# A change to a kernel

A Trainium2 kernel in raw Bass. Each change is traced through the code before it is run; then its result is given, and at the end why.

## The inputs

From the reference program:

~~~python
D_MODEL = 1024
BATCH = 1
SEQ = 256
DEPTH = 2
GRID_W = 64
CTX_LEN = 256
HEAD_DIM = 64
A_Q_HEADS = 8
A_KV_HEADS = 2
B_Q_HEADS = 8
B_KV_HEADS = 2
C_HEADS = 16
Q_BLOCK = 128
WINDOW = 128
NA_ROWS = 8
NA_COLS = 16
ROPE_THETA = 10000.0
D_FF = 2816
N_EXPERTS = 8
TOP_K = 2
D_FF_EXPERT = 3584
N_MOD = 6
EPS = 1e-6
NEG_INF = -1e30
ATTN_SCALE = HEAD_DIM ** -0.5
kernel_name = 'hybrid_dit_prefix_block'
_drawn_inputs = setup_inputs
def setup_inputs(seed: int = 0) -> dict:
    key = jax.random.key(seed)
    keys = iter(jax.random.split(key, 64))
    ne, no = (DEPTH + 1) // 2, DEPTH // 2
    in_even = (A_Q_HEADS + 2 * A_KV_HEADS + B_Q_HEADS + 2 * B_KV_HEADS) * HEAD_DIM
    mix_even = (A_Q_HEADS + B_Q_HEADS) * HEAD_DIM
    mix_odd = C_HEADS * HEAD_DIM
    def normal(shape, scale):
        return scale * jax.random.normal(next(keys), shape, jnp.float32)
    def gain(shape):
        return 1.0 + normal(shape, 0.05)
    return {
        'x': normal((BATCH, SEQ, D_MODEL), 1.0),
        'c': normal((BATCH, D_MODEL), 1.0),
        'ctx': normal((BATCH, CTX_LEN, D_MODEL), 1.0),
        'c_ctx': normal((D_MODEL,), 1.0),
        'e_w_mod': normal((ne, D_MODEL, N_MOD * D_MODEL), D_MODEL ** -0.5),
        'e_b_mod': normal((ne, N_MOD * D_MODEL), 0.02),
        'e_g_pre_mix': gain((ne, D_MODEL)),
        'e_g_post_mix': gain((ne, D_MODEL)),
        'e_g_pre_ffn': gain((ne, D_MODEL)),
        'e_g_post_ffn': gain((ne, D_MODEL)),
        'e_w_in': normal((ne, D_MODEL, in_even), D_MODEL ** -0.5),
        'e_w_out': normal((ne, mix_even, D_MODEL), mix_even ** -0.5),
        'e_g_q': gain((ne, HEAD_DIM)),
        'e_g_k': gain((ne, HEAD_DIM)),
        'e_sink': normal((ne, B_Q_HEADS), 0.5),
        'e_w_gate': normal((ne, D_MODEL, D_FF), D_MODEL ** -0.5),
        'e_w_up': normal((ne, D_MODEL, D_FF), D_MODEL ** -0.5),
        'e_w_down': normal((ne, D_FF, D_MODEL), D_FF ** -0.5),
        'o_w_mod': normal((no, D_MODEL, N_MOD * D_MODEL), D_MODEL ** -0.5),
        'o_b_mod': normal((no, N_MOD * D_MODEL), 0.02),
        'o_g_pre_mix': gain((no, D_MODEL)),
        'o_g_post_mix': gain((no, D_MODEL)),
        'o_g_pre_ffn': gain((no, D_MODEL)),
        'o_g_post_ffn': gain((no, D_MODEL)),
        'o_w_in': normal((no, D_MODEL, 3 * mix_odd), D_MODEL ** -0.5),
        'o_w_out': normal((no, mix_odd, D_MODEL), mix_odd ** -0.5),
        'o_rpb': normal((no, C_HEADS, 2 * NA_ROWS - 1, 2 * NA_COLS - 1), 0.1),
        'o_w_router': normal((no, D_MODEL, N_EXPERTS), D_MODEL ** -0.5),
        'o_w_gate': normal((no, N_EXPERTS, D_MODEL, D_FF_EXPERT), D_MODEL ** -0.5),
        'o_w_up': normal((no, N_EXPERTS, D_MODEL, D_FF_EXPERT), D_MODEL ** -0.5),
        'o_w_down': normal((no, N_EXPERTS, D_FF_EXPERT, D_MODEL), D_FF_EXPERT ** -0.5),
    }
def setup_inputs(seed=0):
    import zlib
    import numpy as np
    out = dict(_drawn_inputs(seed))
    spreads = {}
    factors = {'e_g_q': 8.0, 'e_g_k': 4.078, 'e_sink': 8.0, 'o_g_post_ffn': 2.94, 'o_rpb': 3.788}
    for name, (base, spread) in spreads.items():
        noise = np.random.default_rng([zlib.crc32(name.encode()), seed]).standard_normal(out[name].shape)
        drawn = base * np.exp(spread * noise) if base else spread * noise
        out[name] = __import__('jax').numpy.asarray(drawn.astype(out[name].dtype))
    for name, factor in factors.items():
        out[name] = (out[name] * factor).astype(out[name].dtype)
    return out
~~~

## The kernel

This version passes the check below. Parts that the changes do not touch are left out, as marked.

~~~python
from contextlib import ExitStack
import concourse.bass as bass
from concourse import mybir
import numpy as np
P = 128
D = 1024
KD = D // P
SEQ = 256
CTX = 256
TILES = (SEQ + CTX) // P
LAT_TILES = SEQ // P
GRID_W = 64
# ... lines 13 to 16 left out
D_FFE = 3584
EXPERTS = 8
# ... lines 19 to 32 left out
N = 512
SLOT = 4 * N
RAW = 6
SPLIT = 3
FFC = 256
CHUNKS_E = D_FF // FFC
CHUNKS_O = D_FFE // FFC
ITEM_SLOTS = 3 * CHUNKS_O
ITEM_COLS = 12
PER_MOD = 2 * (N_MOD * D // N)
# ... lines 43 to 50 left out
MOE_S = WOUT1_S + 4
# ... lines 52 to 82 left out
    first = np.clip(qc - NA_COLS // 2, 0, GRID_W - NA_COLS)
# ... lines 84 to 88 left out
class Chain:
    def __init__(self, eng, sem):
        self.eng, self.sem, self.n = eng, sem, 0
    def add(self, ins):
        ins.then_inc(self.sem, 1)
        self.n = self.n + 1
    def wait(self):
        self.eng.wait_ge(self.sem, self.n)
def build(nc, a):
    with ExitStack() as ctx:
# ... lines 99 to 104 left out
        raw = sb("raw", [P, RAW, SLOT])
# ... lines 106 to 109 left out
        hh = sb("hh", [P, KD, N], F32R)
        hl = sb("hl", [P, KD, N], F32R)
# ... lines 112 to 132 left out
        with ExitStack() as even:
# ... lines 134 to 137 left out
            with ExitStack() as s:
                qkv = sb("qkv", [P, TILES, QKV_E], F32, s)
                qk_t = sb("qk_t", [P, 10, N], F32, s)
                mod_row = sb("mod_row", [P, 2, N], F32, s)
            with ExitStack() as s:
# ... lines 143 to 145 left out
                f_silu = sb("f_silu", [P, 2, FFC], F32, s)
                f_h = sb("f_h", [P, 2, FFC], F32, s)
                f_hth = sb("f_hth", [P, 2, 2, 2 * P], F32R, s)
                f_htl = sb("f_htl", [P, 2, 2, 2 * P], F32R, s)
        with ExitStack() as s:
            o_q = sb("o_q", [P, 8, SEQ], F32, s)
            o_k = sb("o_k", [P, 8, N], F32, s)
            o_v = sb("o_v", [P, TILES, D], F32, s)
            o_bias = sb("o_bias", [P, 4, SEQ], F32, s)
            o_p = sb("o_p", [P, 2, 2, N], F32, s)
            o_pt = sb("o_pt", [P, 2, 2, N], F32, s)
        with ExitStack() as s:
            m_gate = sb("m_gate", [P, 1, D], F32, s)
            m_tmp = sb("m_tmp", [P, 2, D], F32, s)
            m_mod = sb("m_mod", [P, 2, KD, P], F32, s)
            m_acc = sb("m_acc", [P, 2, D], F32, s)
            h_hi = sb("h_hi", [P, 2, D], F32R, s)
            h_lo = sb("h_lo", [P, 2, D], F32R, s)
            m_silu = sb("m_silu", [P, 1, FFC], F32, s)
            m_h = sb("m_h", [P, 1, FFC], F32, s)
            m_hth = sb("m_hth", [P, 2, 2, P], F32R, s)
            m_htl = sb("m_htl", [P, 2, 2, P], F32R, s)
            m_y = m_tmp[:, 0, :]
            pick = sb("pick", [P, 2, P], F32R, s)
            put = sb("put", [P, 2, P], F32, s)
            put_t = sb("put_t", [P, 2, P], F32, s)
# ... lines 172 to 182 left out
        ps = ctx.enter_context(nc.psum_tensor("ps", [P, 8, N], F32))
# ... lines 184 to 189 left out
        raw_landed = [sem(f"raw_landed{i}") for i in range(RAW)]
        hi_ready, lo_ready, slot_used = (sem(n) for n in ("hi_ready", "lo_ready", "slot_used"))
        mods = [sems(f"mod{i}", "bc_hi bc_lo row turned taken") for i in range(2)]
        act_chain, dve_chain = sem("act_chain"), sem("dve_chain")
# ... lines 194 to 197 left out
        resids = [sems(f"resid{i}", "root x") for i in range(5)]
        gemms = [sems(f"gemm{i}", "act dve") for i in range(2)]
        ffns = [sems(f"ffn{i}", "silu h t hi lo") for i in range(3)]
# ... lines 201 to 204 left out
        route_ready, pick_ready, gathered, ht_hi, ht_lo = (sem(n) for n in
                                                           ("route_ready", "pick_ready", "gathered", "ht_hi", "ht_lo"))
        put_ready, put_turned, put_t_ready, y_copied, scattered = (
            sem(n) for n in ("put_ready", "put_turned", "put_t_ready", "y_copied", "scattered"))
        acc_added = [sem(f"acc_added{t}") for t in range(2)]
        out_stored = sem("out_stored")
        def used(s, turns=0):
            return slot_used, turns * RAW + s + 1
        even_plan = {"groups": 2 * TILES, "even": True}
        odd_plan = {"groups": 4, "even": False}
        qkv_p = [[qkv[:, b, i * GROUP_E:i * GROUP_E + N] for i in range(2)] for b in range(2)]
        qkv_pt = [[qkv[:, 2 + b, i * GROUP_E:i * GROUP_E + N] for i in range(2)] for b in range(2)]
        def qkv_parts(n, t):
# ... lines 218 to 222 left out
            if n == 1:
                return [(qkv[:, t, N:GROUP_E], src[:, 0:256]),
# ... lines 225 to 227 left out
        def nkeys(plan, g):
            return N if not plan["even"] or g // 2 < LAT_TILES else CTX
# ... lines 230 to 237 left out
        def attention_act(act, s, plan, p, pt, mod_copy, split_to):
            pairs = 4 * plan["groups"]
            for at in range(pairs + 6):
# ... lines 241 to 253 left out
                if 1 <= at <= pairs:
                    n = nkeys(plan, (at - 1) // 4)
                    act.wait_ge(s["t"], at)
                    act.activation(buf(pt, (at - 1) % 2, 0)[:, 0:n], ps[:, 4, 0:n], ACT.Copy).then_inc(s["pta"], 1)
# ... lines 258 to 262 left out
                for half in range(2):
                    last = at - 4 - half
                    if last >= 0 and last % 8 == 7 and last < pairs:
                        t = last // 8
                        act.wait_ge(s["ot"], 2 * t + half + 1)
                        act.activation(hh[:, 4 * half:4 * half + 4, t * P:(t + 1) * P],
                                       ps[:, 7, :].rearrange("p (k n) -> p k n", n=P), ACT.Copy).then_inc(s["oth"], 1)
        block = ctx.enter_context(nc.Block())
        @block.sync
        def _(sp):
# ... lines 273 to 282 left out
            def fill(s, pairs, turns=0):
                before = s - RAW
                if before >= 0:
                    sp.wait_ge(lo_ready, turns * RAW + before + 1)
                for dst, src in pairs:
                    sp.dma_start(dst, src).then_inc(raw_landed[s % RAW], 16)
            def fill_projection(s, w, n, half):
                dst = raw[:, s % RAW, :].rearrange("p (k n) -> p k n", n=N)
                src = w.rearrange("o (k p) n -> p (o k) n", p=P)[:, 4 * half:4 * half + 4, n * N:(n + 1) * N]
                fill(s, [(dst[:, 0:2], src[:, 0:2]), (dst[:, 2:4], src[:, 2:4])])
            def fill_all(first, w, chunks):
                for n in range(chunks):
                    for half in range(2):
                        fill_projection(first + 2 * n + half, w, n, half)
            def swiglu_stream(first, chunks, wg, wu, wd, expert_k, expert_b, item_turns):
                def gu(s, kk, turns, j):
                    for half in range(2):
                        dst = raw[:, (s + half) % RAW, :].rearrange("p (k n) -> p k n", n=N)
                        k0 = bass.ds(expert_k + 4 * half, 4)
                        c0 = bass.ds(j * 2 * FFC + kk * FFC, FFC)
                        fill(s + half, [(dst[:, :, 0:FFC], wg[:, k0, c0]), (dst[:, :, FFC:N], wu[:, k0, c0])], turns)
                def down(s, kk, turns, j):
                    dst = raw[:, s % RAW, :].rearrange("p (b n) -> p b n", n=D)
                    b0 = expert_b + j * 4 + 2 * kk
                    fill(s, [(dst[:, b:b + 1], wd[:, bass.ds(b0 + b, 1)]) for b in range(2)], turns)
                gu(first, 0, item_turns, 0)
# ... lines 309 to 311 left out
                body(1, item_turns, 0)
                with sp.Fori(0, (chunks - 2) // 2) as j:
                    body(2, item_turns + j, j)
                    body(3, item_turns + j, j)
                if chunks % 2:
                    body(chunks - 1, item_turns, 0)
                down(first + 3 * chunks - 1, chunks - 1, item_turns, 0)
# ... lines 319 to 330 left out
            turns_per_item = ITEM_SLOTS // RAW
            with sp.Fori(0, EXPERTS - 1) as i:
                swiglu_stream(MOE_S, CHUNKS_O, og, ou, od, i * KD, i * (D_FFE // P), i * turns_per_item)
            sp.wait_ge(route_ready, 1)
            n_items = sp.value_load(table[0:1, ITEM_COLS:ITEM_COLS + 1], min_val=EXPERTS, max_val=EXPERTS + 3)
            with sp.Fori(EXPERTS - 1, n_items) as i:
                e = sp.value_load(table[0:1, bass.ds(i, 1)], min_val=0, max_val=EXPERTS - 1)
                swiglu_stream(MOE_S, CHUNKS_O, og, ou, od, e * KD, e * (D_FFE // P), i * turns_per_item)
            for ahead in range(2):
                dst = raw[:, (MOE_S + ahead) % RAW, :].rearrange("p (k n) -> p k n", n=N)
                fill(MOE_S + ahead, [(dst[:, 0:2], og[:, 0:2, 0:N]), (dst[:, 2:4], og[:, 2:4, 0:N])], n_items * turns_per_item)
            sp.wait_ge(resids[4]["x"], 2)
# ... lines 343 to 384 left out
        def _(act):
            chain = Chain(act, act_chain)
            ahead = [0]
            def hi(s, turns=0):
                act.wait_ge(raw_landed[s % RAW], turns * 32 + 32 * (s // RAW + 1))
                if s >= SPLIT:
                    act.wait_ge(*used(s - SPLIT, turns))
                act.activation(whi[:, s % SPLIT, :], raw[:, s % RAW, :], ACT.Copy).then_inc(hi_ready, 1)
# ... lines 393 to 396 left out
            def spread_conditioning(m):
                act.activation(hh[:, :, 3 * P:4 * P].rearrange("p k (j n) -> p k j n", j=2),
                               silu_c[:].unsqueeze(3).to_broadcast([P, KD, 2, P // 2]), ACT.Copy).then_inc(m["bc_hi"], 1)
            def mod_copy(m, layer, n, bank):
# ... lines 401 to 403 left out
                act.activation(mod_row[:, n % 2, :], ps[:, bank, :], ACT.Copy).then_inc(m["row"], 1)
            def norm(m, tiles, junk, mod_tile, dst=None):
                for i, t in enumerate(tiles):
                    if i:
                        chain.wait()
                    chain.add(act.activation(junk, x_tile(t), ACT.Square, accum_out=ssq[:, i:i + 1]))
                chain.wait()
                act.activation(root[:, 0:len(tiles)], ssq[:, 0:len(tiles)], ACT.Sqrt, scale=1.0 / D,
                               bias=eps[:, 0:1]).then_inc(m["root"], 1)
                for i, t in enumerate(tiles):
                    if dst is None:
                        act.wait_ge(m["t1"], i + 1)
                        act.activation(hh[:, :, i * P:(i + 1) * P], mod_tile[:, i % 2], ACT.Copy).then_inc(m["hi"], 1)
                    else:
                        act.wait_ge(router["back"], i + 1)
                        act.activation(dst[:, i, :], ps[:, 2 + 2 * i:4 + 2 * i, :].rearrange("p b n -> p (b n)"),
                                       ACT.Copy).then_inc(m["hi"], 1)
            def gate(g, dst, n, bank=6):
                for j in range(n):
                    act.wait_ge(g["bc"], j + 1)
                    act.activation(dst[:, j, :], ps[:, bank - 2 * j:bank + 2 - 2 * j, :].rearrange("p b n -> p (b n)"),
                                   ACT.Copy).then_inc(g["sb"], 1)
            def resid(r, tiles, y_ready, y_of, junk):
                for i, t in enumerate(tiles):
                    act.wait_ge(*y_ready(i))
                    if i >= 1:
                        act.wait_ge(r["x"], i)
                    chain.add(act.activation(junk[:, i % 2, :], y_of(i), ACT.Square, accum_out=ssq[:, i:i + 1]))
                    chain.wait()
                    act.activation(root[:, i:i + 1], ssq[:, i:i + 1], ACT.Sqrt, scale=1.0 / D,
                                   bias=eps[:, 0:1]).then_inc(r["root"], 1)
            def swiglu(f, first, m_tiles, silu, hth):
                def silu_chunk(kk, turns):
                    act.wait_ge(*used(first + (3 * kk if kk else 1), turns))
                    act.activation(silu[:], ps[:, 0:m_tiles, 0:FFC], ACT.Silu).then_inc(f["silu"], 1)
                def turned(kk, turns):
                    act.wait_ge(f["t"], turns * 2 + kk + 1)
                    cols = 2 * m_tiles * P
                    act.activation(hth[:, kk % 2].rearrange("p b n -> p (b n)"), ps[:, m_tiles, 0:cols],
                                   ACT.Copy).then_inc(f["hi"], 1)
                def body(kk, turns):
                    if kk:
                        hi(first + 3 * kk + 1, turns)
                    hi(first + 3 * kk + 2, turns)
                    silu_chunk(kk, turns)
# ... lines 449 to 460 stand in the diff
                if chunks % 2:
                    body(chunks - 1, item_turns)
                hi(first + 3 * chunks + 1, item_turns)
            act.wait_ge(st["vt"], 2)
            act.activation(silu_c[:], ps[:, 0, 80:96].rearrange("p (j k) -> p k j", j=2), ACT.Silu).then_inc(st["silu_c"], 1)
            act.wait_ge(st["silu_c"], 1)
            spread_conditioning(mods[0])
            for n in range(PER_MOD // 2):
                split_to(M0_S + 2 * n + 3)
                mod_copy(mods[0], 0, n, n % 2)
                split_to(M0_S + 2 * n + 4)
            act.wait_ge(x_loaded, 32)
            act.wait_ge(st["pool"], 3)
            norm(norms[0], range(TILES), o_sb[:], f_mod)
            for n in range(3):
                split_to(WIN0_S + 2 * n + 3)
                for t in range(2):
                    act.wait_ge(*used(WIN0_S + 2 * n + 1))
                    for dst, src in qkv_parts(n, t):
                        ins = act.activation(dst, src, ACT.Copy)
                    ins.then_inc(gemms[0]["act"], 1)
# ... lines 482 to 488 left out
            for i in range(0, 10, 2):
                act.wait_ge(qk["t"], i + 1)
                act.activation(qk_t[:, i, :], ps[:, 1 + i % 6, :], ACT.Copy,
# ... lines 492 to 495 left out
            resid(resids[0], range(TILES), lambda i: used(WOUT0_S + 3), lambda i: ps[:, 2 * i:2 * i + 2, :].rearrange("p b n -> p (b n)"), f_tmp)
            for n, (first, tiles) in enumerate(((FFA_S, (0, 1)), (FFB_S, (2, 3)))):
                act.wait_ge(resids[n]["x"], 4 if n == 0 else 2)
                norm(norms[1 + n], tiles, f_tmp[:, 0, :], f_mod)
                gate(gates[1 + n], f_gate, 1)
                swiglu_all(ffns[n], first, 2, CHUNKS_E, f_silu, f_hth, 0)
                ahead[0] = first + 3 * CHUNKS_E + 2
                resid(resids[1 + n], tiles, lambda i, first=first: used(first + 3 * CHUNKS_E - 1),
                      lambda i: ps[:, 3 + 2 * i:5 + 2 * i, :].rearrange("p b n -> p (b n)"), f_tmp)
            act.wait_ge(resids[2]["x"], 2)
            norm(norms[3], range(TILES), f_tmp[:, 0, :], f_mod)
            for n in range(6):
                split_to(WIN1_S + 2 * n + 3)
                for b in range(2):
                    act.wait_ge(*used(WIN1_S + 2 * n + 1))
                    src = ps[:, (n % 2) * 4 + b, :]
                    if n < 2:
                        ins = act.activation(o_q[:, 4 * n + b, :], src[:, 0:SEQ], ACT.Copy, scale=SCALE)
                    elif n < 4:
                        ins = act.activation(o_k[:, 4 * (n - 2) + b, :], src, ACT.Copy)
                    else:
                        ins = act.activation(o_v[:, b, (n - 4) * N:(n - 3) * N], src, ACT.Copy)
                    ins.then_inc(gemms[1]["act"], 1)
                split_to(WIN1_S + 2 * n + 4)
            attention_act(act, attns[1], odd_plan, o_p, o_pt, mod_copy, split_to)
            gate(gates[3], m_gate, 1)
            split_to(WOUT1_S + 5)
            resid(resids[3], (0, 1), lambda i: used(WOUT1_S + 3), lambda i: ps[:, 2 * i:2 * i + 2, :].rearrange("p b n -> p (b n)"), m_tmp)
            act.wait_ge(resids[3]["x"], 2)
            norm(norms[4], (0, 1), m_tmp[:, 0, :], m_mod, h_hi)
            gate(gates[4], m_gate, 1, 0)
            act.wait_ge(router["exp"], 1)
            act.activation(gw[:, :, 1:2], gw[:, :, 0:1], ACT.Exp).then_inc(router["ex"], 1)
            def ht(i):
# ... lines 530 to 535 stand in the diff
                def put_turn():
# ... lines 537 to 546 stand in the diff
            ahead = [0]
            def lo(s, turns=0):
                dve.wait_ge(hi_ready, turns * RAW + s + 1)
                dve.tensor_tensor(wlo[:, s % SPLIT, :], raw[:, s % RAW, :], whi[:, s % SPLIT, :].bitcast(F32),
                                  ALU.subtract).then_inc(lo_ready, 1)
            def split_to(s):
                while ahead[0] <= s:
                    lo(ahead[0])
                    ahead[0] += 1
            def spread_conditioning(m):
                dve.wait_ge(m["bc_hi"], 1)
                v = [b[:, :, 3 * P:4 * P].rearrange("p k (j n) -> p k j n", j=2) for b in (hl, hh)]
                for j in range(2):
                    ins = dve.tensor_tensor(v[0][:, :, j], silu_c[:, :, j].unsqueeze(2).to_broadcast([P, KD, P // 2]),
                                            v[1][:, :, j].bitcast(F32), ALU.subtract)
                ins.then_inc(m["bc_lo"], 1)
            def mod_take(m, layer, n, bank):
                dve.wait_ge(m["turned"], n + 1)
                src = ps[:, bank, :].rearrange("p (b x) -> p b x", x=P)[:, :, 0:P:P // 2]
                dve.tensor_tensor(mod[:, layer, 4 * n:4 * n + 4, :], src,
                                  vt[:, layer, 4 * n:4 * n + 4].unsqueeze(2).to_broadcast([P, 4, 2]), ALU.add).then_inc(m["taken"], 1)
            def coefficients(layer, ready):
# ... lines 569 to 576 left out
            def norm(m, tiles, layer, which, xn, mod_tile, coef, banks, dst=None):
                dve.wait_ge(m["root"], 1)
                chain.add(dve.reciprocal(rstd[:, 0:len(tiles)], root[:, 0:len(tiles)]))
                chain.wait()
# ... lines 581 to 585 left out
                def modulate(i, t):
                    j = 0 if t < LAT_TILES else 1
                    dve.wait_ge(m["xt"], i + 1)
                    if i >= 2:
                        if dst is None:
# ... lines 591 to 598 left out
                def split(i):
                    dve.wait_ge(m["hi"], i + 1)
                    if dst is None:
# ... lines 602 to 608 left out
                for i, t in enumerate(tiles):
# ... lines 610 to 612 left out
                    if dst is None:
                        split(i)
                if dst is not None:
                    for i in range(n):
                        split(i)
            def resid(r, tiles, g, y_of, gate_tile, tmp):
                for i, t in enumerate(tiles):
                    dve.wait_ge(r["root"], i + 1)
                    chain.add(dve.reciprocal(rstd[:, i:i + 1], root[:, i:i + 1]))
                    chain.wait()
                    j = 0 if len(tiles) == 2 or t < LAT_TILES else 1
                    dve.wait_ge(g["sb"], j + 1)
                    chain.add(dve.scalar_tensor_tensor(tmp[:, i % 2, :], y_of(i), rstd[:, i:i + 1], gate_tile[:, j, :],
                                                       ALU.mult, ALU.mult))
                    chain.wait()
                    dve.tensor_tensor(x_tile(t), x_tile(t), tmp[:, i % 2, :], ALU.add).then_inc(r["x"], 1)
            def swiglu_body(f, first, m_tiles, silu, h, hth, htl):
                def body(kk, turns):
# ... lines 631 to 633 left out
                    dve.wait_ge(f["silu"], turns * 2 + kk + 1)
                    dve.tensor_tensor(h[:], silu[:], ps[:, 0:m_tiles, FFC:N], ALU.mult).then_inc(f["h"], 1)
                    lo(first + 3 * kk + 3, turns)
                    dve.wait_ge(f["hi"], turns * 2 + kk + 1)
                    cols = 2 * m_tiles * P
                    dve.tensor_tensor(htl[:, kk % 2].rearrange("p b n -> p (b n)"), ps[:, m_tiles, 0:cols],
                                      hth[:, kk % 2].rearrange("p b n -> p (b n)").bitcast(F32),
                                      ALU.subtract).then_inc(f["lo"], 1)
                return body
            def swiglu_all(f, first, m_tiles, chunks, silu, h, hth, htl, item_turns, in_head=None):
                body = swiglu_body(f, first, m_tiles, silu, h, hth, htl)
                body(0, item_turns)
                if in_head is not None:
                    in_head()
                body(1, item_turns)
                with dve.Fori(0, (chunks - 2) // 2) as j:
                    body(2, item_turns + j)
                    body(3, item_turns + j)
                if chunks % 2:
                    body(chunks - 1, item_turns)
                lo(first + 3 * chunks + 1, item_turns)
            def attention(s, plan, p, pt):
                pairs = 4 * plan["groups"]
                for at in range(pairs + 6):
                    if at < pairs:
# ... lines 659 to 663 left out
                        if has_sink(plan, g):
                            chain.add(ins)
                            chain.wait()
                            chain.add(dve.tensor_tensor(nm, nm, neg_sink[:, h:h + 2], ALU.min))
                            chain.wait()
# ... lines 669 to 675 left out
                    if last >= 0 and last % 4 == 3 and last < pairs:
# ... lines 677 to 679 left out
                        if has_sink(plan, g):
                            chain.add(dve.tensor_tensor(total, total, sink_exp[:, g % 2, :], ALU.add))
                            chain.wait()
# ... lines 683 to 686 left out
                        chain.wait()
                        dve.tensor_tensor(o_sb[:, (g % 2) * N:(g % 2 + 1) * N].rearrange("p (h d) -> p h d", d=DH),
# ... lines 689 to 736 left out
            chain.wait()
# ... lines 738 to 744 left out
            for t in range(TILES):
                v = qkv[:, t, 0:QK_E].rearrange("p (h d) -> p h d", d=DH)
                chain.wait()
                chain.add(dve.tensor_tensor(v, v, qk_inv[:, 10 * t:10 * t + 10].unsqueeze(2).to_broadcast([P, 10, DH]), ALU.mult))
                chain.wait()
# ... lines 750 to 756 left out
                chain.wait()
                for g in range(2 if t < LAT_TILES else 0):
# ... lines 759 to 765 left out
                    chain.wait()
# ... lines 767 to 782 left out
            resid(resids[0], range(TILES), gates[0], lambda i: ps[:, 2 * i:2 * i + 2, :].rearrange("p b n -> p (b n)"),
                  f_gate, f_tmp)
            for n, (first, tiles) in enumerate(((FFA_S, (0, 1)), (FFB_S, (2, 3)))):
                norm(norms[1 + n], tiles, 0, 1, f_tmp, f_mod, st["coef0"], (0, 2))
                swiglu_all(ffns[n], first, 2, CHUNKS_E, f_silu, f_h, f_hth, f_htl, 0)
                ahead[0] = first + 3 * CHUNKS_E + 2
                resid(resids[1 + n], tiles, gates[1 + n], lambda i: ps[:, 3 + 2 * i:5 + 2 * i, :].rearrange("p b n -> p (b n)"),
                      f_gate, f_tmp)
            norm(norms[3], range(TILES), 1, 0, f_tmp, f_mod, st["coef1"], (0, 2))
            for n in range(6):
                split_to(WIN1_S + 2 * n + 3)
                for b in range(2, 4):
# ... lines 795 to 800 left out
                    else:
                        ins = dve.tensor_copy(o_v[:, b, (n - 4) * N:(n - 3) * N], src)
# ... lines 803 to 806 left out
            resid(resids[3], (0, 1), gates[3], lambda i: ps[:, 2 * i:2 * i + 2, :].rearrange("p b n -> p (b n)"),
                  m_gate, m_tmp)
            norm(norms[4], (0, 1), 1, 1, m_tmp, m_mod, st["coef1"], (0, 0), (h_hi, h_lo))
# ... lines 810 to 812 left out
            chain.wait()
            for t in range(2):
                chain.add(dve.max(top[:, t, :], logits[:, t, :]))
            chain.wait()
# ... lines 817 to 819 left out
            chain.wait()
# ... lines 821 to 823 left out
            chain.wait()
            chain.add(dve.reciprocal(gw[:, :, 2:3], gw[:, :, 2:3]))
            chain.wait()
            chain.add(dve.tensor_tensor(gw[:, :, 3:4], gw[:, :, 1:2], gw[:, :, 2:3], ALU.mult))
            for t in range(2):
                chain.add(dve.tensor_scalar(hot[:, t, 0, :], e8, top_f[:, t, 0:1], None, ALU.is_equal))
                chain.wait()
# ... lines 831 to 833 left out
                chain.wait()
# ... lines 835 to 840 left out
            chain.wait()
            chain.add(dve.tensor_scalar(over[:, 0, 4:12], ps[:, 6, 32:40], float(P), None, ALU.is_gt))
            for step in range(3):
                chain.wait()
                d = 1 << step
                chain.add(dve.tensor_tensor(over[:, step + 1, 4:12], over[:, step, 4:12], over[:, step, 4 - d:12 - d], ALU.add))
            for j in range(4):
                chain.wait()
                chain.add(dve.scalar_tensor_tensor(over_hot[:, j, :], over[:, 3, 4:12], float(j + 1), over[:, 0, 4:12],
                                                   ALU.is_equal, ALU.mult))
                chain.wait()
                chain.add(dve.tensor_tensor(over_tmp[:], items[:, :, 0:EXPERTS],
                                            over_hot[:, j, :].unsqueeze(1).to_broadcast([P, 7, EXPERTS]), ALU.mult))
                chain.wait()
                chain.add(dve.tensor_reduce(items[:, :, EXPERTS + j], over_tmp[:], AX_X, ALU.add))
            chain.wait()
            chain.add(dve.tensor_scalar(items[:, 0:2, EXPERTS:ITEM_COLS], items[:, 0:2, EXPERTS:ITEM_COLS], float(P), None,
                                        ALU.subtract))
            chain.add(dve.tensor_copy(table[0:1, 0:ITEM_COLS], items[0:1, 6, :]))
            dve.tensor_scalar(table[0:1, ITEM_COLS:ITEM_COLS + 1], over[0:1, 3, 11:12], float(EXPERTS), None,
                              ALU.add).then_inc(route_ready, 1)
            iota = const[:, C_IOTA:C_TRI]
            def make_pick(i):
                for t in range(2):
                    ins = dve.tensor_scalar(pick[:, t, :], iota, items[:, t, bass.ds(i, 1)], items[:, 2 + t, bass.ds(i, 1)],
                                            ALU.is_equal, ALU.mult)
                    ins.then_inc(pick_ready, 1)
            def ht(i):
                dve.wait_ge(ht_hi, i + 1)
                dve.tensor_copy(hl[:, :, 0:P], ps[:, 6:8, :].rearrange("p b (k n) -> p (b k) n", n=P)).then_inc(ht_lo, 1)
            make_pick(0)
            dve.wait_ge(gathered, 1)
            ht(0)
# ... lines 874 to 892 stand in the diff
            def use(s, turns=0):
                pe.wait_ge(lo_ready, turns * RAW + s + 1)
            def product(out, lhs, rhs, start, stop):
                (lh, ll), (rh, rl) = lhs, rhs
                pe.matmul(out, lh, rh, start=start, stop=False)
                pe.matmul(out, ll, rh, start=False, stop=False)
                return pe.matmul(out, lh, rl, start=False, stop=stop)
            def both(s, a0, a1):
                q = s % SPLIT
                return whi[:, q, a0:a1], wlo[:, q, a0:a1]
            def tokens(k, a0, a1):
                return hh[:, k, a0:a1], hl[:, k, a0:a1]
            def mod_rows(first, n, bank):
                for half in range(2):
                    s = first + 2 * n + half
                    use(s)
                    for kk in range(4):
                        k = 4 * half + kk
                        ins = product(ps[:, bank, :], tokens(k, 3 * P, 4 * P), both(s, kk * N, (kk + 1) * N),
                                      k == 0, k == KD - 1)
                    ins.then_inc(slot_used, 1)
            def mod_turn(m, n, bank):
# ... lines 915 to 927 left out
                        ins = pe.transpose(ps[:, banks[i % 2] + k // 4, (k % 4) * P:(k % 4 + 1) * P],
                                           xn[:, i % 2, k * P:(k + 1) * P], ident)
                    ins.then_inc(m["xt"], 1)
            def broadcast_gate(g, layer, which, streams, bank=6):
                for n, j in enumerate(streams):
                    for k in range(KD):
                        ins = pe.matmul(ps[:, bank - 2 * n + k // 4, (k % 4) * P:(k % 4 + 1) * P],
                                        coef_g[:, layer, which, k, j:j + 1].to_broadcast([P, P]), ident,
                                        start=True, stop=True)
                    ins.then_inc(g["bc"], 1)
            def project(first, chunks, tiles, bank_of, before=None, tile_ready=None):
                for n in range(chunks):
                    if before is not None:
                        before(n)
                    for half in range(2):
                        s = first + 2 * n + half
                        use(s)
                        for t in tiles:
                            if tile_ready is not None and n == 0 and half == 0:
                                pe.wait_ge(tile_ready, t + 1)
                            for kk in range(4):
                                k = 4 * half + kk
# ... lines 950 to 956 stand in the diff
                        use(s, turns)
                        for m in range(m_tiles):
                            for k4 in range(4):
                                k = 4 * half + k4
                                ins = product(ps[:, m, :], tokens(k, m * P, (m + 1) * P), both(s, k4 * N, (k4 + 1) * N),
                                              k == 0, k == KD - 1)
                        ins.then_inc(slot_used, 1)
                def turn(kk, turns):
                    pe.wait_ge(f["h"], turns * 2 + kk + 1)
                    for b in range(2):
                        for m in range(m_tiles):
                            c0 = (b * m_tiles + m) * P
                            ins = pe.transpose(ps[:, m_tiles, c0:c0 + P], h[:, m, b * P:(b + 1) * P], ident)
                    ins.then_inc(f["t"], 1)
                def down(kk, s, turns, start=False, stop=False):
                    use(s, turns)
                    pe.wait_ge(f["hi"], turns * 2 + kk + 1)
                    pe.wait_ge(f["lo"], turns * 2 + kk + 1)
                    for m in range(m_tiles):
                        for nh in range(2):
                            for b in range(2):
                                ins = product(ps[:, y_bank + 2 * m + nh, :],
                                              (hth[:, kk % 2, b, m * P:(m + 1) * P], htl[:, kk % 2, b, m * P:(m + 1) * P]),
                                              both(s, b * D + nh * N, b * D + (nh + 1) * N),
                                              start and b == 0, stop and b == 1)
                    ins.then_inc(slot_used, 1)
                def body(kk, turns):
                    gate_up(kk, turns)
# ... lines 985 to 999 stand in the diff
                def scores(at):
                    g = at // 4
                    if at >= 2:
                        pe.wait_ge(s["p"], at - 1)
                    for i in range(2):
                        h = 2 * (at % 4) + i
                        out = ps[:, 2 * (at % 2) + i, 0:nkeys(plan, g)]
                        t = g // 2
                        if plan["even"]:
                            half, col, key0 = h // 4, 5 * (g % 2), 0 if t < LAT_TILES else SEQ
                            rows = slice(DH * half, DH * (half + 1))
                            masked = g % 2 == 1 and t < LAT_TILES
                            ins = pe.matmul(out, qk_t[rows, col + h % 4, t * P:(t + 1) * P], qk_t[rows, col + 4, key0:N],
                                            start=True, stop=not masked)
                            if masked:
                                c0 = (1 - t) * P
                                ins = pe.matmul(out[:, c0:c0 + P], ident, const[:, C_WIN + t * P:C_WIN + (t + 1) * P],
                                                start=False, stop=True)
                        else:
                            h += 8 * (g % 2)
                            rows = slice(DH * (h % 2), DH * (h % 2 + 1))
# ... lines 1021 to 1129 left out
            for n, (first, stream) in enumerate(((FFA_S, 0), (FFB_S, 1))):
# ... lines 1131 to 1134 left out
                swiglu(ffns[n], first, 2, CHUNKS_E, f_h, f_hth, f_htl, 3)
            norm(norms[3], TILES, (0, 2), f_tmp)
            pe.wait_ge(norms[3]["lo"], TILES)
            for n in range(6):
# ... lines 1139 to 1141 left out
                for half in range(2):
                    s = WIN1_S + 2 * n + half
                    use(s)
                    for b in range(4):
                        for kk in range(4):
                            k = 4 * half + kk
                            out = ps[:, (n % 2) * 4 + b, :]
                            if n < 4:
                                width = SEQ if n < 2 else N
                                ins = product(out[:, 0:width], both(s, kk * N + b * P, kk * N + (b + 1) * P),
                                              tokens(k, 0, width), k == 0, k == KD - 1)
                            else:
                                ins = product(out, tokens(k, b * P, (b + 1) * P), both(s, kk * N, (kk + 1) * N),
# ... lines 1155 to 1162 left out
            norm(m, 2, (0, 0), m_tmp)
# ... lines 1164 to 1170 left out
                for k in range(KD):
                    ins = pe.transpose(ps[:, 2 + 2 * i + k // 4, (k % 4) * P:(k % 4 + 1) * P], m_mod[:, i, k, :], ident)
                ins.then_inc(router["back"], 1)
            broadcast_gate(gates[4], 1, 1, (0,), 0)
            pe.wait_ge(router["sel"], 2)
            tri = const[:, C_TRI:C_E8]
            sel = [items[:, 2 + t, 0:EXPERTS] for t in range(2)]
            pe.matmul(ps[:, 6, 16:24], tri, sel[0], start=True, stop=True)
            pe.matmul(ps[:, 6, 24:32], ones[:], sel[0], start=True, stop=False)
            pe.matmul(ps[:, 6, 24:32], tri, sel[1], start=False, stop=True)
            pe.matmul(ps[:, 6, 32:40], ones[:], sel[0], start=True, stop=False)
            pe.matmul(ps[:, 6, 32:40], ones[:], sel[1], start=False, stop=True).then_inc(router["rank"], 1)
            def gather(i):
                pe.wait_ge(pick_ready, i * 2 + 2)
                for part, src in enumerate((h_hi, h_lo)):
                    for k in range(KD):
                        for t in range(2):
                            ins = pe.matmul(ps[:, 4 + 2 * part + k // 4, (k % 4) * P:(k % 4 + 1) * P],
                                            src[:, t, k * P:(k + 1) * P], pick[:, t, :], start=(t == 0), stop=(t == 1))
                ins.then_inc(gathered, 1)
            pe.wait_ge(m["lo"], 2)
            gather(0)
# ... lines 1193 to 1216 stand in the diff
        "o_w_gate", "o_w_up", "o_w_down"]
def kernel(**inputs):
    import concourse.bacc as _bacc
    from concourse.bass_utils import run_bass_kernel_spmd as _run
    nc = _bacc.Bacc("TRN2", target_bir_lowering=False, num_devices=1)
    arrays, args = {}, {}
    given = {name: np.ascontiguousarray(inputs[name]) for name in _INS}
    given["constants"] = shape_constants()
    for name, x in given.items():
        arrays[f"in_{name}"] = x
        args[name] = nc.dram_tensor(f"in_{name}", x.shape, mybir.dt.from_np(x.dtype), kind="ExternalInput").ap()
    args["out"] = nc.dram_tensor("out_0", (1, SEQ, D), F32, kind="ExternalOutput").ap()
    build(nc, args)
    r = _run(nc, [arrays], core_ids=[0])
    return r.results[0]["out_0"]
~~~

## The check

Each version is built for the chip and then run in the instruction-level simulator with its race detector on. The run must end, and the outputs must be finite and agree with the reference within bounds. A version can fail by a data race, a semaphore race, a deadlock, NaN or inf, wrong values, a read of memory that it has not written, or a refusal by the build. The simulator fills memory that was never written with NaN and refuses most reads of bytes that still belong to an earlier tile. The race detector takes semaphore waits and drains, with what follows from them, as order. Queue order serves between TensorE's matmuls and transposes, except in the row-tile case below; on another engine it does not order a compute instruction's write after an earlier compute instruction's read, whatever the distance. It also counts as data races, when nothing orders them, two engines on one PSUM bank and 32-partition quadrant, reads included; two matmuls from different row tiles of one tiling mode into one bank and quadrant; and two Pool instructions in which different Q7 cores both read or both write the same 16 partitions, the cores being counted from each operand's start partition. A wait on an engine's compute instruction covers its earlier compute instructions. Most reads of SBUF or PSUM bytes last written under another tensor's name are refused, padding included.

## Change 1, to the kernel above

~~~diff
--- before.py
+++ after.py
@@ -449,12 +449,12 @@
                     hi(first + 3 * kk + 3, turns)
                     turned(kk, turns)
                 return body
-            def swiglu_all(f, first, m_tiles, chunks, silu, hth, item_turns, in_head=None):
+            def swiglu_all(f, first, m_tiles, chunks, silu, hth, item_turns, after_second=None):
                 body = swiglu(f, first, m_tiles, silu, hth)
                 body(0, item_turns)
-                if in_head is not None:
-                    in_head()
                 body(1, item_turns)
+                if after_second is not None:
+                    after_second()
                 with act.Fori(0, (chunks - 2) // 2) as j:
                     body(2, item_turns + j)
                     body(3, item_turns + j)
@@ -530,6 +530,11 @@
                 act.wait_ge(gathered, i + 1)
                 act.activation(hh[:, :, 0:P], ps[:, 4:6, :].rearrange("p b (k n) -> p (b k) n", n=P), ACT.Copy).then_inc(ht_hi, 1)
             ht(0)
+            act.wait_ge(acc_added[0], 1)
+            act.activation(m_y, m_acc[:, 0, :], ACT.Copy).then_inc(y_copied, 1)
+            act.activation(put_t[:].rearrange("p t n -> p (t n)"), m_acc[:, 0, 0:2 * P], ACT.Copy).then_inc(put_t_ready, 1)
+            chain.add(act.activation(m_silu[:], m_acc[:, 0:1, 0:FFC], ACT.Silu))
+            chain.wait()
             act.wait_ge(route_ready, 1)
             n_items = act.value_load(table[0:1, ITEM_COLS:ITEM_COLS + 1], min_val=EXPERTS, max_val=EXPERTS + 3)
             with act.Fori(0, n_items) as i:
@@ -537,10 +542,10 @@
                     act.wait_ge(put_turned, i + 1)
                     act.activation(put_t[:].rearrange("p t n -> p (t n)"), ps[:, 4, 0:2 * P], ACT.Copy).then_inc(put_t_ready, 1)
                 swiglu_all(ffns[2], MOE_S, 1, CHUNKS_O, m_silu, m_hth, i * (ITEM_SLOTS // RAW), put_turn)
+                ht(i + 1)
                 act.wait_ge(*used(MOE_S + ITEM_SLOTS - 1, i * (ITEM_SLOTS // RAW)))
                 act.activation(m_y, ps[:, 2:4, :].rearrange("p b n -> p (b n)"), ACT.Copy).then_inc(y_copied, 1)
-                ht(i + 1)
-            resid(resids[4], (0, 1), lambda i: (acc_added[1], n_items + 1), lambda i: m_acc[:, i, :], m_tmp)
+            resid(resids[4], (0, 1), lambda i: (acc_added[1], n_items + 2), lambda i: m_acc[:, i, :], m_tmp)
         @block.vector
         def _(dve):
             chain = Chain(dve, dve_chain)
@@ -874,19 +879,22 @@
             for t in range(2):
                 dve.memset(m_acc[:, t, :], 0.0).then_inc(acc_added[t], 1)
             n_items = dve.value_load(table[0:1, ITEM_COLS:ITEM_COLS + 1], min_val=EXPERTS, max_val=EXPERTS + 3)
+            def add_scattered(i):
+                for t in range(2):
+                    dve.wait_ge(scattered, i * 2 + t + 1)
+                    dve.wait_ge(acc_added[t], i + 1)
+                    dve.tensor_tensor(m_acc[:, t, :], m_acc[:, t, :], ps[:, 4 + 2 * t:6 + 2 * t, :].rearrange("p b n -> p (b n)"),
+                                      ALU.add).then_inc(acc_added[t], 1)
             with dve.Fori(0, n_items) as i:
-                def make_put():
+                def in_head():
+                    add_scattered(i)
                     for t in range(2):
                         dve.tensor_scalar(put[:, t, :], iota, items[:, t, bass.ds(i, 1)], items[:, 4 + t, bass.ds(i, 1)],
                                           ALU.is_equal, ALU.mult).then_inc(put_ready, 1)
                     make_pick(i + 1)
-                swiglu_all(ffns[2], MOE_S, 1, CHUNKS_O, m_silu, m_h, m_hth, m_htl, i * (ITEM_SLOTS // RAW), make_put)
+                swiglu_all(ffns[2], MOE_S, 1, CHUNKS_O, m_silu, m_h, m_hth, m_htl, i * (ITEM_SLOTS // RAW), in_head)
                 ht(i + 1)
-                for t in range(2):
-                    dve.wait_ge(scattered, i * 2 + t + 1)
-                    dve.wait_ge(acc_added[t], i + 1)
-                    dve.tensor_tensor(m_acc[:, t, :], m_acc[:, t, :], ps[:, 2 * t:2 * t + 2, :].rearrange("p b n -> p (b n)"),
-                                      ALU.add).then_inc(acc_added[t], 1)
+            add_scattered(n_items)
             resid(resids[4], (0, 1), gates[4], lambda i: m_acc[:, i, :], m_gate, m_tmp)
         @block.tensor
         def _(pe):
@@ -950,7 +958,8 @@
                                 ins = product(ps[:, bank_of(n, t), :], tokens(k, t * P, (t + 1) * P),
                                               both(s, kk * N, (kk + 1) * N), k == 0, k == KD - 1)
                         ins.then_inc(slot_used, 1)
-            def swiglu(f, first, m_tiles, chunks, h, hth, htl, y_bank, item_turns=0, in_head=None, y_free=None):
+            def swiglu(f, first, m_tiles, chunks, h, hth, htl, y_bank, item_turns=0, after_first=None, after_second=None,
+                       before_last=None):
                 def gate_up(kk, turns):
                     for half in range(2):
                         s = first + (3 * kk - 1 if kk else 0) + half
@@ -985,15 +994,19 @@
                     down(kk - 1, first + 3 * kk + 1, turns, start=(kk == 1))
                     turn(kk, turns)
                 gate_up(0, item_turns)
+                if after_first is not None:
+                    after_first()
                 turn(0, item_turns)
-                if in_head is not None:
-                    in_head()
                 body(1, item_turns)
+                if after_second is not None:
+                    after_second()
                 with pe.Fori(0, (chunks - 2) // 2) as j:
                     body(2, item_turns + j)
                     body(3, item_turns + j)
                 if chunks % 2:
                     body(chunks - 1, item_turns)
+                if before_last is not None:
+                    before_last()
                 down(chunks - 1, first + 3 * chunks - 1, item_turns, stop=True)
             def attention(s, plan, p, pt):
                 pairs = 4 * plan["groups"]
@@ -1193,24 +1206,31 @@
             pe.wait_ge(gates[4]["sb"], 1)
             pe.wait_ge(route_ready, 1)
             n_items = pe.value_load(table[0:1, ITEM_COLS:ITEM_COLS + 1], min_val=EXPERTS, max_val=EXPERTS + 3)
+            def scatter(i):
+                pe.wait_ge(y_copied, i + 1)
+                pe.wait_ge(put_t_ready, i + 1)
+                for t in range(2):
+                    for nh in range(2):
+                        ins = pe.matmul(ps[:, 4 + 2 * t + nh, :], put_t[:, t, :], m_y[:, nh * N:(nh + 1) * N], start=True, stop=True)
+                    ins.then_inc(scattered, 1)
             with pe.Fori(0, n_items) as i:
                 pe.wait_ge(ht_hi, i + 1)
                 pe.wait_ge(ht_lo, i + 1)
-                pe.wait_ge(acc_added[0], i + 1)
                 def turn_put():
                     pe.wait_ge(put_ready, i * 2 + 2)
+                    pe.wait_ge(acc_added[0], i + 2)
                     for t in range(2):
                         ins = pe.transpose(ps[:, 4, t * P:(t + 1) * P], put[:, t, :], ident)
                     ins.then_inc(put_turned, 1)
-                    pe.wait_ge(acc_added[1], i + 1)
-                swiglu(ffns[2], MOE_S, 1, CHUNKS_O, m_h, m_hth, m_htl, 2, i * (ITEM_SLOTS // RAW), turn_put)
-                pe.wait_ge(put_t_ready, i + 1)
-                gather(i + 1)
-                pe.wait_ge(y_copied, i + 1)
-                for t in range(2):
-                    for nh in range(2):
-                        ins = pe.matmul(ps[:, 2 * t + nh, :], put_t[:, t, :], m_y[:, nh * N:(nh + 1) * N], start=True, stop=True)
-                    ins.then_inc(scattered, 1)
+                def gather_next():
+                    pe.wait_ge(acc_added[1], i + 2)
+                    pe.wait_ge(put_t_ready, i + 2)
+                    gather(i + 1)
+                swiglu(ffns[2], MOE_S, 1, CHUNKS_O, m_h, m_hth, m_htl, 2, i * (ITEM_SLOTS // RAW),
+                       lambda: scatter(i), turn_put, gather_next)
+            pe.wait_ge(ht_hi, n_items + 1)
+            pe.wait_ge(ht_lo, n_items + 1)
+            scatter(n_items)
 _INS = ["x", "c", "ctx", "c_ctx", "e_w_mod", "e_b_mod", "e_g_pre_mix", "e_g_post_mix", "e_g_pre_ffn", "e_g_post_ffn",
         "e_w_in", "e_w_out", "e_g_q", "e_g_k", "e_sink", "e_w_gate", "e_w_up", "e_w_down", "o_w_mod", "o_b_mod",
         "o_g_pre_mix", "o_g_post_mix", "o_g_pre_ffn", "o_g_post_ffn", "o_w_in", "o_w_out", "o_rpb", "o_w_router",
~~~

### Trace

1. The diff, in order.
   - ACT `swiglu_all`: the hook moves from after `body(0)` to after `body(1)`.
   - ACT prologue: after `ht(0)`, a wait on `acc_added[0]`, then three activations from `m_acc` into `m_y`, `put_t` and `m_silu`.
   - ACT item loop: `ht(i + 1)` goes before the `m_y` copy, and the `resid` threshold becomes `n_items + 2`.
   - DVE: `add_scattered(i)` reads banks 4 to 7 and runs in the item's head, with one more call after the loop.
   - PE `swiglu`: three hooks; `y_free` goes.
   - PE item loop: scatter(i) writes banks 4 to 7 after `gate_up(0)`, `turn_put` comes after `body(1)`, the gather before the last `down`, and `scatter(n_items)` after the loop.

2. Arguments. The call passes `m_h, m_hth, m_htl, 2, i * 7`, then scatter, `turn_put` and `gather_next`, which match `after_first, after_second, before_last`. The two FF calls stop at `y_bank` 3. No printed line of `swiglu` uses `y_free`.

3. Are the prologue's operands written and shaped right? `m_acc[:, 0, :]` is memset under its own name, with `acc_added[0]` at 1. `m_y` is `m_tmp[:, 0, :]`, 1024 columns on both sides; `put_t` takes 256 from 256; `m_silu` is [128,1,256] from [128,1,256]. All are SBUF to SBUF on ScalarE, so the operands are legal.

4. Does the write of `m_y` hit an older reader of `m_tmp`? PE transposes read `m_tmp` in `norm`, before `gather(0)` on its queue. `ht(0)` on ACT waits `gathered` 1, which covers them. DVE's earlier uses are covered by `acc_added[0]`. ACT's own Square into `m_tmp[:, 0, :]` fed the root, which DVE waited on before producing what PE transposed, so that is ordered too.

5. ACT's three reads of `m_acc` against DVE's first add into it. `add_scattered(0)` waits `scattered` 1. PE's scatter(0) waited `y_copied` 1 and `put_t_ready` 1, covering the first two reads. The third is the Silu read, after both. It is followed by `chain.wait()`, and DVE's `body(0)` has waited `f["silu"]`, which ACT raises only after that wait. The read is ordered. The same wait orders the dummy `m_silu` write before `silu_chunk(0)`.

6. Counts, item 0.
   - Start: `y_copied` 1, `put_t_ready` 1, `acc_added` 1 and 1.
   - scatter(0) needs 1 and 1, multiplies zeros by zeros, and takes `scattered` to 2.
   - DVE waits `scattered` 1 and 2 with `acc_added[t]` 1, adds zero, and raises both to 2.
   - `turn_put` waits `put_ready` 2 and `acc_added[0]` 2; `put_turned` becomes 1.
   - ACT's `put_turn` waits 1, so `put_t_ready` becomes 2.
   - `gather_next` waits `acc_added[1]` 2, `put_t_ready` 2, `pick_ready` 4. `make_pick(0)` and `make_pick(1)` give 4.
   - The `m_y` copy takes `y_copied` to 2.

7. Counts, item 5 and the end. scatter(5) waits 6 and 6: one from the prologue plus items 0 to 4, so it pairs item 4's `y` with item 4's `put_t`. `turn_put` waits `acc_added[0]` 7: memset plus adds 0 to 5. With `n_items` = 11, after the loop scatter(11) waits 12 and 12, present from prologue plus items 0 to 10. DVE waits `scattered` 23 and 24; twelve scatters give 24. `acc_added[1]` ends at 13, and `resid` waits `n_items + 2` = 13. Every item is added once. `make_pick(11)` reads column 11 of 12, in range.

8. PSUM banks 4 to 7. Gather writes all four; ACT `ht` reads 4 and 5, DVE `ht` reads 6 and 7. PE waits `ht_hi` and `ht_lo` at i+1 before the item, so scatter(i) finds them free. DVE reads 4 and 5 after `scattered` 2i+1 while PE may write 6 and 7: different banks. `turn_put` writes bank 4 only, after the add of t=0. ACT reads bank 4 and raises `put_t_ready` i+2, which the gather waits for, with `acc_added[1]` for 6 and 7. The final scatter is preceded by `ht_hi` and `ht_lo` at n+1. No two engines meet in one bank, the collision the Trainium skill's PSUM page describes.

9. Banks 2 and 3. `down(0)` of item i writes them in `body(1)`. ACT's copy of item i-1 reads them and raises `y_copied` to i+1, which scatter(i), earlier on the PE queue, waits for. For item 0, the norm's readers are closed by `pe.wait_ge(m["lo"], 2)`. Banks 0 and 1: `turn` waited `f["h"]`, and the last `down` waited `hi` and `lo`, so the next item's `gate_up(0)` and `turn(0)` are clear.

10. Does the early `ht(i + 1)` overwrite tokens still in use? It writes `hh[:, :, 0:P]` after `gathered` i+2. All 14 `gate_up` calls precede that gather on PE, and a wait covers earlier instructions. The last `down` reads only `m_hth`, `m_htl` and the weights. `hl` is written after `ht_hi`, so it follows transitively.

11. Reused SBUF. The `m_y` copy of item i waits for the item's last `slot_used`, after scatter(i)'s read. `put_t` is rewritten after `put_turned` i+1, and scatter(i) precedes the transposes. `put` and `pick` are rewritten on DVE after `scattered` 2i+2; the transposes of item i-1 and gather(i) precede that scatter on PE. `resid` puts junk in `m_tmp` only after `acc_added[1]` reaches n+2, hence after the last scatter read.

12. Can the queues lock? PE at scatter(i) wants ACT's `m_y` copy of item i-1, which ACT issues before the new item's first `hi`. `gate_up(0)` uses slots first and first+1, converted by the previous item's tail. Gather before the last `down` needs only in-head work of DVE and ACT. ACT's tail `hi(first+43)` waits used of first+40, which `down(12)` frees before the gather. ACT then waits `gathered`, then the last `down`, whose slot first+41 was already converted in `body(13)`. PE's `turn(0)` waits `f["h"]`, and DVE has no wait on the scatter before that. ACT's `put_turn` after `turned(1)` matches PE's `turn_put` after `turn(1)`, and DVE's `in_head` precedes its `body(1)`, so its increments come first. No cycle appears.

13. Semaphore meeting: `y_copied` and `put_t_ready` are raised by ACT only, `acc_added` by DVE only, `scattered` by PE only, each in queue order. No wait can be met by a foreign increment.

14. Weighing: no fault was found. The riskiest new access is DVE's first add into `m_acc[:, 0, :]` against ACT's Silu read of it, closed by `chain.wait()` and DVE's wait on `f["silu"]`. Next is the split use of banks 4 to 7, closed by the two `acc_added` waits and `put_t_ready`. The sum over items is the same with an extra zero term, so the forecast is a pass.

Verdict before the run: it passes the check (chance of passing: 88 in 100).

### Result

The version passed the check.

## Why change 1 passed

A near version failed with a data race:

~~~text
RaceCondition: Single-core race (core 0)
WRITE(m_tmp) without proper synchronization with prior op READ(m_tmp) which is PE instruction #9162, but this WRITE is only synchronized with PE instructions through #9161.
Prior Instruction I-8317 :  PE Matmult out=[dt.float32@ps_set+3072:[[4096, 128], [1, 512]]] in=[dt.float32@m_tmp_set:[[2048, 128], [1, 512]], dt.float32@put_t_set+128:[[256, 128], [1, 128]]] start_tensor_calc=True stop_tensor_calc=True tile_size=(128, 128) tile_position=(0, 0) 
[cut]
~~~

From that version to this one:

~~~diff
--- before.py
+++ after.py
@@ -546,5 +546,5 @@
                 act.wait_ge(*used(MOE_S + ITEM_SLOTS - 1, i * (ITEM_SLOTS // RAW)))
                 act.activation(m_y, ps[:, 2:4, :].rearrange("p b n -> p (b n)"), ACT.Copy).then_inc(y_copied, 1)
-            resid(resids[4], (0, 1), lambda i: (acc_added[i], n_items + 2), lambda i: m_acc[:, i, :], m_tmp)
+            resid(resids[4], (0, 1), lambda i: (acc_added[1], n_items + 2), lambda i: m_acc[:, i, :], m_tmp)
         @block.vector
         def _(dve):
~~~

The weakest place is the end of the kernel, where ACT's `resid` uses `m_tmp` as junk for its Square. Row 0 of `m_tmp` is `m_y`, which all four matmuls of `scatter(n_items)` read.

The passing line waits for `acc_added[1]` at `n_items + 2` before either tile. That value counts the memset plus `n_items + 1` adds. The last add for t = 1 first waits for `scattered` at `2 * n_items + 2`, raised by the fourth matmul, so every read of `m_y` is done.

The near version waited for `acc_added[i]`. For tile 0 that follows only the t = 0 add, hence only the first two matmuls. The message names a PE read of `m_tmp` with `put_t_set+128` and output at 3072, which is 3072 / 512 = bank 6: t = 1, nh = 0. Synchronization reached #9161, likely the last t = 0 matmul, and missed #9162. The message does not name the writing instruction; it is likely that Square.

The deciding rule is the check's: a write after another engine's read needs a wait that covers the read. The semaphore arithmetic is in the code.

The trace in hindsight. The forecast was right. Step 11 decided it: junk goes into `m_tmp` only after `acc_added[1]` reaches n+2, "hence after the last scatter read". Step 7 supplies the count: for 11 items, 12 scatters give `scattered` 24, and `acc_added[1]` ends at 1 + 12 = 13.

Step 14 ranks the Silu read of `m_acc` as riskiest, while the near run failed at the `resid` wait. In step 12, the DVE conversions at the head of its `body` are in left-out lines. The pass settles the simulator's view of the lock and bank doubts in steps 8, 9 and 12; on a chip this was not run.

To carry over. When a result buffer doubles as scratch after a loop and its last reader is a multi-part matmul group, check that the scratch write waits on the semaphore of the final part, since the counter of an earlier part leaves later reads open.
